# A change to a kernel

A Trainium2 kernel in raw Bass. Each change is traced through the code before it is run; then its result is given, and at the end why.

## The inputs

From the reference program:

~~~python
D_MODEL = 2048
BATCH = 1
SEQ = 256
DEPTH = 1
HEAD_DIM = 128
N_SB_HEADS = 8
N_DSA_HEADS = 8
N_IDX_HEADS = 16
IDX_DIM = 64
ROPE_THETA = 500000.0
ROPE_DIM = HEAD_DIM // 4
IDX_ROPE_DIM = IDX_DIM // 4
MAX_TOPK = 256
D_FF = 5632
CONV_WIDTH = 3
Q_BLOCK = 128
EPS = 1e-6
SB_W = N_SB_HEADS * HEAD_DIM
DSA_W = N_DSA_HEADS * HEAD_DIM
IDX_QW = N_IDX_HEADS * IDX_DIM
IN_SPLITS = (SB_W, SB_W, SB_W, DSA_W, DSA_W, DSA_W, IDX_QW, IDX_DIM, N_IDX_HEADS, D_MODEL, D_MODEL)
IN_COLS = sum(IN_SPLITS)
IN_OFFSETS = tuple(int(v) for v in np.cumsum(IN_SPLITS)[:-1])
kernel_name = "hybrid_stickbreak_dsa_convffn"
_drawn_inputs = setup_inputs
def setup_inputs(seed: int = 0) -> dict:
    key = jax.random.key(seed)
    ks = jax.random.split(key, 13)
    f32 = jnp.float32
    x = jax.random.normal(ks[0], (BATCH, SEQ, D_MODEL), f32)
    positions = jnp.broadcast_to(jnp.arange(SEQ, dtype=jnp.int32), (BATCH, SEQ))
    attn_norm_g = 1.0 + 0.02 * jax.random.normal(ks[1], (D_MODEL,), f32)
    w_in = jax.random.normal(ks[2], (D_MODEL, IN_COLS), f32) * D_MODEL ** -0.5
    q_norm_g = 1.0 + 0.02 * jax.random.normal(ks[3], (HEAD_DIM,), f32)
    k_norm_g = 1.0 + 0.02 * jax.random.normal(ks[4], (HEAD_DIM,), f32)
    w_branch = jax.random.normal(ks[5], (SB_W + DSA_W, D_MODEL), f32) * SB_W ** -0.5
    w_out = jax.random.normal(ks[6], (D_MODEL, D_MODEL), f32) * D_MODEL ** -0.5
    ffn_norm_g = 1.0 + 0.02 * jax.random.normal(ks[7], (D_MODEL,), f32)
    w_up = jax.random.normal(ks[8], (D_MODEL, 2 * D_FF), f32) * D_MODEL ** -0.5
    conv_w = jax.random.normal(ks[9], (CONV_WIDTH, 2 * D_FF), f32) * CONV_WIDTH ** -0.5
    conv_b = 0.01 * jax.random.normal(ks[10], (2 * D_FF,), f32)
    w_down = jax.random.normal(ks[11], (D_FF, D_MODEL), f32) * D_FF ** -0.5
    return {"x": x, "positions": positions, "attn_norm_g": attn_norm_g, "w_in": w_in,
            "q_norm_g": q_norm_g, "k_norm_g": k_norm_g, "w_branch": w_branch, "w_out": w_out,
            "ffn_norm_g": ffn_norm_g, "w_up": w_up, "conv_w": conv_w, "conv_b": conv_b,
            "w_down": w_down}
def setup_inputs(seed=0):
    import zlib
    import numpy as np
    out = dict(_drawn_inputs(seed))
    spreads = {}
    factors = {'attn_norm_g': 3.152, 'q_norm_g': 8.0, 'k_norm_g': 8.0, 'ffn_norm_g': 3.947, 'conv_b': 8.0}
    for name, (base, spread) in spreads.items():
        noise = np.random.default_rng([zlib.crc32(name.encode()), seed]).standard_normal(out[name].shape)
        drawn = base * np.exp(spread * noise) if base else spread * noise
        out[name] = __import__('jax').numpy.asarray(drawn.astype(out[name].dtype))
    for name, factor in factors.items():
        out[name] = (out[name] * factor).astype(out[name].dtype)
    return out
~~~

## The kernel

This version passes the check below. Parts that the changes do not touch are left out, as marked.

~~~python
import math
import numpy as np
import concourse.bass as bass
from concourse import mybir
from contextlib import ExitStack
def hybrid_layer(nc, x, positions, attn_norm_g, w_in, q_norm_g, k_norm_g, w_branch, w_out,
                 ffn_norm_g, w_up, conv_w, conv_b, w_down, out):
    f32 = mybir.dt.float32
    f32r = mybir.dt.float32r
    i32 = mybir.dt.int32
    ACT = mybir.ActivationFunctionType
    ALU = mybir.AluOpType
    AX = mybir.AxisListType
    ds = bass.ds
    P = 128
    S, D = x.shape[1], x.shape[2]
    TH = S // P
    KT = D // P
    HD = 128
    NH = 8
    NI, ID = 16, 64
    FF = w_down.shape[0]
    FT = FF // P
    TOPK = min(256, S // 4)
    EPS = 1e-6
    SCALE = HD ** -0.5
    IDX_SCALE = ID ** -0.5 * NI ** -0.5
    HALF = HD // 4 // 2
    IHALF = ID // 4 // 2
    GRP = 512
    CK = 2
    CPG = KT // CK
    BLOCK = 2 * GRP
    SLOTS = 4
    AHEAD = 3
    NB = 5
    TAIL_AT = 7 * BLOCK
    TAIL = ID + NI
    TAIL_CK = 4
    GATE_AT = TAIL_AT + TAIL
    KEYS = P + S
    C_ROWS = KT // TAIL_CK
    C_HEADS = C_ROWS + NB * 2 * CPG
    C_GATES = C_HEADS + 4 * CPG
    C_BRANCH = C_GATES + 8 * CPG
    C_OUT = C_BRANCH + 4 * CPG
    C_UP = C_OUT + 4 * CPG
    NU = FF // GRP
    C_DOWN = C_UP + NU * 2 * CPG
    for first in (C_ROWS, C_HEADS, C_GATES, C_BRANCH, C_OUT, C_UP, C_DOWN):
        assert first % SLOTS == 0
    NONCAUSAL, TAKEN, MASKED = -1e38, -3e38, -1e30
    ROUND = 1.5 * 2.0 ** 23
    TWO_PI_A, TWO_PI_B = 6.28125, 0.00193500518798828125
    TWO_PI_C = 2 * math.pi - TWO_PI_A - TWO_PI_B
    SIN_MAX = 3.1415925
    FREQS = [float(np.float32(500000.0) ** np.float32(-i / HALF)) for i in range(HALF)]
    ctx = ExitStack()
    with ctx:
        KB = 1024
        ARENA = 206 * KB
        arena = ctx.enter_context(nc.sbuf_tensor("arena", [P, ARENA // 4], f32))
        base = nc.lookup_mloc(arena).addr
        def at(name, shape, offset, dtype=f32):
            assert offset + 4 * int(np.prod(shape)) <= ARENA
            return nc.alloc_sbuf_tensor_at(name, [P, *shape], dtype, offset=base + offset)
        def sem(name):
            return ctx.enter_context(nc.semaphore(name))
# ... lines 69 to 72 left out
        xn = at("xn", [TH, D], 72 * KB)
# ... lines 74 to 112 left out
        rstd2 = at("rstd2", [TH], Z0 + 96)
        top = at("top", [2], Z0 + 128)
        ntop = at("ntop", [2], Z0 + 160)
        psum_e = at("psum_e", [2], Z0 + 192)
        pinv = at("pinv", [2], Z0 + 224)
        sb_scale = at("sb_scale", [1], Z0 + 256)
        ikT = at("ikT", [2, S], 104 * KB)
        iq = at("iq", [TH, 4, ID], 106 * KB)
        iqT = at("iqT", [2, S], 108 * KB)
        relu = [at(f"relu{i}", [2, KEYS], (110 + 3 * i) * KB) for i in range(2)]
        rot_i = at("rot_i", [2, TH, 4, 2 * IHALF], 116 * KB)
        tailT = at("tailT", [S], 125 * KB)
        rows_in = at("rows_in", [6, P], 118 * KB)
        freq = at("freq", [HALF], 121 * KB)
        ang = at("ang", [2, TH, HALF], 121 * KB + 256)
# ... lines 128 to 155 left out
        banks = [ctx.enter_context(nc.psum_tensor(f"bank{i}", [P, 512], f32)) for i in range(8)]
        A, B = banks[:4], banks[4:]
# ... lines 158 to 175 left out
        sin_done = sem("sin_done")
        cos_set = sem("cos_set")
        ss_done = sem("ss_done")
        var_done = sem("var_done")
        inv_done = sem("inv_done")
        rstd_done = sem("rstd_done")
        xn_done = sem("xn_done")
        params_T = sem("params_T")
        params_done = sem("params_done")
        xT_full = sem("xT_full")
        xT_hi = sem("xT_hi")
        xT_lo = sem("xT_lo")
        tailT_half = sem("tailT_half")
# ... lines 189 to 192 left out
        wix_done = sem("wix_done")
        kix_a = sem("kix_a")
        kix_b = sem("kix_b")
        kix_done = sem("kix_done")
        kixT_full = sem("kixT_full")
        ikT_zero = sem("ikT_zero")
        ikT_done = sem("ikT_done")
        score_zero = sem("score_zero")
        iq_rot = sem("iq_rot")
        iq_done = sem("iq_done")
        iqT_full = sem("iqT_full")
        iqT_done = sem("iqT_done")
        sc_full = sem("sc_full")
# ... lines 206 to 285 left out
        def wait_alone(engine, semaphore, value):
            engine.wait_ge(semaphore, value)
            engine.sem_inc(passed, 1)
        def prime(engine, *semaphores):
            for s in semaphores:
                engine.sem_inc(s, 1)
        def wait_full(engine, full, group, count, bank, end):
            if bank < count - 1:
                engine.wait_ge(full, (count - 1) * group + bank + 1)
            else:
                engine.wait_ge(w_used, end)
        @block.sync
        def _(sp):
            def load(slot, dst, src):
                sp.dma_start(dst, src).then_inc(w_landed[slot], 16)
            def load_group(c0, w, step, col, n=CPG, width=GRP, per=CK):
                for j in range(n):
                    wait_alone(sp, lo_done, c0 + j - AHEAD + step)
                    rows = w[j * per * P:(j + 1) * per * P, ds(col, width)]
                    load(j % SLOTS, raw[j % SLOTS][:, :].rearrange("p (k c) -> p k c", k=per),
                         rows.rearrange("(k p) c -> p k c", p=P))
# ... lines 307 to 341 left out
        def _(act):
            def split(c0, step=0, slots=1, width=2 * GRP):
                s = c0 % SLOTS
                act.wait_ge(w_landed[s], 16 * (c0 // SLOTS + 1) + 16 * slots * step)
                if c0 >= SLOTS:
                    act.wait_ge(w_used, c0 - SLOTS + 1 + SLOTS * slots * step)
                act.activation(hi[s][:, 0:width], raw[s][:, 0:width], ACT.Copy)\
                    .then_inc(hi_done, 1)
            def norm_rstd(k):
                act.wait_ge(inv_done, k + 1)
                act.activation(rstd2[:, :], inv2[:, :], ACT.Sqrt).then_inc(rstd_done, 1)
            def transposed_hi(dst, gain, k, kts):
                for kt in kts:
                    act.wait_ge(xT_full, k * KT + kt + 1)
                    act.activation(dst[:, kt, 0:S], B[kt % 4][:, 0:S], ACT.Copy,
                                   scale=params[:, gain + kt:gain + kt + 1]).then_inc(xT_hi, 1)
            prime(act, relu_done)
            for t in range(TH):
# ... lines 360 to 371 left out
                    act.activation(junk[:, t, half * BLOCK:(half + 1) * BLOCK],
                                   y[:, t, half * BLOCK:(half + 1) * BLOCK], ACT.Square,
                                   accum_out=ss[:, t, half:half + 1]).then_inc(ss_done, 1)
            act.wait_ge(params_T, 1)
            act.activation(params[:, :], B[3][:, 0:2 * KT + 8 * FT], ACT.Copy)\
                .then_inc(params_done, 1)
            norm_rstd(0)
            act.wait_ge(rstd_done, 1)
            act.activation(xn[:, 1, 0:GRP], y[:, 1, 0:GRP], ACT.Copy, scale=rstd2[:, 1:2])\
                .then_inc(xn_done, 1)
            split(0, width=TAIL_CK * TAIL)
            act.wait_ge(params_done, 1)
            for c in range(C_ROWS):
                if c + 1 < C_ROWS:
                    split(c + 1, width=TAIL_CK * TAIL)
                transposed_hi(hT, 0, 0, range(TAIL_CK * c, TAIL_CK * (c + 1)))
            for c in range(C_ROWS, C_ROWS + AHEAD):
                split(c)
            act.wait_ge(w_used, C_ROWS)
            act.activation(tailT[0:TAIL, :], A[2][0:TAIL, S:2 * S], ACT.Copy)\
                .then_inc(tailT_half, 1)
            act.wait_ge(angle_done, 1)
            act.activation(trig[:, :, :, :], ang[:, :, :, :], ACT.Sin).then_inc(sin_done, 1)
            def rows_body(b, index):
                for g in range(2):
                    for j in range(CPG):
                        split(C_ROWS + AHEAD + g * CPG + j, b, 2 * CPG // SLOTS)
                        if not index:
                            if (g, j) == (0, 3):
                                act.wait_ge(tail_full, 1)
                                act.activation(tail[:, :, :], B[1][:, 0:TH * TAIL]
                                               .rearrange("p (t c) -> p t c", t=TH),
                                               ACT.Copy).then_inc(tok_done, TH)
                            if (g, j) == (1, 4):
                                act.wait_ge(kixT_full, 1)
                                act.wait_ge(ikT_zero, 1)
                                for h in range(2):
                                    rows = slice(h * ID, (h + 1) * ID)
                                    act.activation(ikT[rows, h, :], B[0][rows, 0:S], ACT.Copy)\
                                        .then_inc(ikT_done, 1)
                            continue
                        if g == 0 and j == 5:
                            act.wait_ge(iqT_full, 1 + b)
                            act.activation(iqT[:, :, :], B[0][:, :], ACT.Copy)\
                                .then_inc(iqT_done, 1)
                        if g == 1 and j in (1, 5):
                            pair = j // 4
                            at0, at1 = (B[1], B[2]) if pair == 0 else (B[3], B[0])
                            act.wait_ge(sc_full, 4 * (b - 1) + 2 * pair + 1)
                            act.activation(relu[pair][:, :, 0:P],
                                           at0[:, 0:2 * P].rearrange("p (h k) -> p h k", h=2),
                                           ACT.Relu).then_inc(relu_done, 1)
                            act.wait_ge(sc_full, 4 * (b - 1) + 2 * pair + 2)
                            act.activation(relu[pair][:, :, P:KEYS],
                                           at1[:, :].rearrange("p (h k) -> p h k", h=2),
                                           ACT.Relu).then_inc(relu_done, 1)
                    for t in range(TH):
                        wait_full(act, tok_full, 2 * b + g, TH, t,
                                  C_ROWS + CPG * (g + 1) + 2 * CPG * b)
                        act.activation(tok[:, ds(NB - 1 - b, 1), t, g * GRP:(g + 1) * GRP],
                                       A[2 * g + t][:, :].unsqueeze(1), ACT.Copy)\
                            .then_inc(tok_done, 1)
# ... lines 434 to 436 left out
            def column_halves(full, done, bank, dst, group, end, tiles=range(4)):
                for ct in tiles:
                    wait_full(act, full, group, 4, ct, end)
                    act.activation(dst[ct][:, :], bank[ct][:, S:2 * S], ACT.Copy).then_inc(done, 1)
            def heads_body(qk, half):
                i = 2 * qk + half
# ... lines 443 to 453 left out
                for r in range(2):
                    act.wait_ge(qn_T, 2 * i + r + 1)
                    act.activation(qkT[:, ds(NH + 2 * i, 2), r * S:(r + 1) * S],
                                   B[r][:, :].rearrange("p (h s) -> p h s", h=2),
                                   ACT.Copy).then_inc(qkT_done, 1)
            act.wait_ge(tok_done, 2 + 4 * NB)
            with act.Fori(0, 2) as qk:
                with act.Fori(0, 2) as half:
                    heads_body(qk, half)
            def gates_body(h):
# ... lines 464 to 489 left out
                for full, done, bank, at_head in ((sb_full, sb_hi, B[2], h),
                                                  (ds_full, ds_hi, B[3], NH + h)):
                    act.wait_ge(full, 1 + h + 1)
                    act.activation(oT[:, ds(at_head, 1), 0:S], bank[:, 0:S].unsqueeze(1),
                                   ACT.Copy).then_inc(done, 1)
            with act.Fori(0, NH) as h:
                gates_body(h)
            def merged_hi(n, ct):
                act.wait_ge(mix_done, 4 * n + ct + 1)
                act.activation(mT[:, ds(4 * n + ct, 1), 0:S], br[0][ct][:, :].unsqueeze(1),
                               ACT.Copy).then_inc(mT_hi, 1)
            def branch_body(n, before):
                for j in range(CPG):
# ... lines 503 to 541 left out
            def gate_half(n, ct):
                wait_full(act, col_full, 16 + n, 4, ct, C_UP + CPG + 2 * CPG * n)
                act.activation(u[0][ct][:, 2:S + 2], A[ct][:, S:2 * S], ACT.Copy)\
                    .then_inc(part_done, 1)
            def val_half(n, ct):
                wait_full(act, bcol_full, 4 + n, 4, ct, C_UP + 2 * CPG + 2 * CPG * n)
                act.activation(u[1][ct][:, 2:S + 2], B[ct][:, S:2 * S], ACT.Copy)\
                    .then_inc(bpart_done, 1)
            def gate_silu(n, ct):
                e = 4 * n + ct
                act.wait_ge(gate_w0, e + 1)
                act.activation(silu[ct][:, :], conv[0][ct % 2][:, :], ACT.Silu,
                               bias=params[:, ds(2 * KT + 3 * 2 * FT + e, 1)])\
                    .then_inc(silu_done, 1)
            def ff_hi(n, ct):
                e = 4 * n + ct
                act.wait_ge(act_done, e + 1)
                act.activation(ffT[:, ds(e, 1), 0:S], conv[1][ct % 2][:, :].unsqueeze(1),
                               ACT.Copy).then_inc(ffT_hi, 1)
            def up_step(n, j):
                if j < 4:
                    val_half(n - 1, j)
                if j in (3, 5, 7, 9):
                    ff_hi(n - 1, (j - 3) // 2)
            def gate_step(n, j):
                if j < 4:
                    gate_half(n, j)
                if j in (3, 5, 7):
                    gate_silu(n, (j - 3) // 2)
                if j == 7:
                    gate_silu(n, 3)
            def up_body(n, before):
                for j in range(2 * CPG):
# ... lines 575 to 581 left out
                    elif j == 7:
                        act.wait_ge(rms_full, 1)
                        act.activation(rms_row[:, :], B[0][:, 0:S], ACT.Copy).then_inc(rms_done, 1)
                    if j >= CPG:
                        gate_step(n, j - CPG)
# ... lines 587 to 589 left out
            LAST = 3 * SLOTS
# ... lines 591 to 600 left out
        def _(dve):
            def split(c0, step=0, slots=1, width=2 * GRP):
                s = c0 % SLOTS
                dve.wait_ge(hi_done, c0 + 1 + SLOTS * slots * step)
                dve.tensor_tensor(lo[s][:, 0:width], raw[s][:, 0:width],
                                  hi[s][:, 0:width].bitcast(f32), ALU.subtract)\
                    .then_inc(lo_done, 1)
            def norm_piece(p, halves):
                cols = slice(p * GRP, (p + 1) * GRP)
                for t in halves:
                    dve.tensor_scalar(xn[:, t, cols], y[:, t, cols], rstd2[:, t:t + 1], None,
                                      ALU.mult).then_inc(xn_done, 1)
            def mean_squares(k, parts):
                dve.wait_ge(ss_done, 2 * TH + 4 * TH * k)
                dve.tensor_reduce(var2[:, :], ss[:, :, 0:parts], AX.X, ALU.add)\
                    .then_inc(var_done, 1)
                dve.wait_ge(var_done, 2 * k + 1)
                dve.tensor_scalar(var2[:, :], var2[:, :], 1.0 / D, EPS, ALU.mult, ALU.add)\
                    .then_inc(var_done, 1)
                dve.wait_ge(var_done, 2 * k + 2)
                dve.reciprocal(inv2[:, :], var2[:, :]).then_inc(inv_done, 1)
            def transposed_lo(dst, gain, k, kts):
                for kt in kts:
                    dve.wait_ge(xT_hi, k * KT + kt + 1)
                    dve.scalar_tensor_tensor(
                        dst[:, kt, S:2 * S], B[kt % 4][:, 0:S],
                        params[:, gain + kt:gain + kt + 1], dst[:, kt, 0:S].bitcast(f32),
                        ALU.mult, ALU.subtract).then_inc(xT_lo, 1)
            prime(dve, score_add, taken_done, sb_done, ds_done)
            steps = [0]
            def then(instruction):
                steps[0] += 1
                instruction.then_inc(trig_step, 1)
                dve.wait_ge(trig_step, steps[0])
# ... lines 635 to 646 left out
            def flat(t):
                return t[:, :, :, :].rearrange("p a b c -> p (a b c)")
            for piece in (TWO_PI_A, TWO_PI_B, TWO_PI_C):
                then(dve.scalar_tensor_tensor(flat(ang), flat(turn), -piece, flat(ang),
                                              ALU.mult, ALU.add))
            then(dve.tensor_scalar(ang[:, 1, :, :], ang[:, 1, :, :], math.pi / 2, None, ALU.add))
            dve.tensor_scalar(flat(ang), flat(ang), SIN_MAX, -SIN_MAX, ALU.min, ALU.max)\
                .then_inc(angle_done, 1)
            dve.wait_ge(const_sel, 2)
            mean_squares(0, 2)
            dve.wait_ge(rstd_done, 1)
            norm_piece(0, [0])
            dve.wait_ge(params_done, 1)
            split(0, width=TAIL_CK * TAIL)
            for c in range(C_ROWS):
                if c + 1 < C_ROWS:
                    norm_piece(c + 1, range(TH))
                    split(c + 1, width=TAIL_CK * TAIL)
                transposed_lo(hT, 0, 0, range(TAIL_CK * c, TAIL_CK * (c + 1)))
            for c in range(C_ROWS, C_ROWS + AHEAD):
                split(c)
            dve.wait_ge(tailT_half, 1)
            dve.tensor_tensor(tailT[0:TAIL, :], A[2][0:TAIL, 0:S], tailT[0:TAIL, :], ALU.add)\
                .then_inc(tailT_done, 1)
            def tables():
                dve.wait_ge(sin_done, 1)
                for r in range(4):
                    for e in range(2):
                        dve.tensor_copy(cos_d[:, r, e * HALF:(e + 1) * HALF], trig[:, 1, r % 2, :])\
                            .then_inc(cos_set, 1)
                        dve.tensor_scalar(sin_d[:, r, e * HALF:(e + 1) * HALF], trig[:, 0, r % 2, :],
                                          (-1.0, 1.0)[e], None, ALU.mult).then_inc(cos_set, 1)
                for e in range(2):
                    dve.tensor_copy(cos_i[:, :, e * IHALF:(e + 1) * IHALF], trig[:, 1, :, 0:HALF:2])\
                        .then_inc(cos_set, 1)
                    dve.tensor_scalar(sin_i[:, :, e * IHALF:(e + 1) * IHALF], trig[:, 0, :, 0:HALF:2],
                                      (-1.0, 1.0)[e], None, ALU.mult).then_inc(cos_set, 1)
            halves = ((0, 0, P), (1, P, KEYS))
            def rows_body(b, index):
                for g in range(2):
                    for j in range(CPG):
                        split(C_ROWS + AHEAD + g * CPG + j, b, 2 * CPG // SLOTS)
                        if not index and (g, j) == (0, 0):
                            tables()
                        if not index and (g, j) == (0, 4):
                            dve.wait_ge(tok_done, TH)
                            dve.tensor_scalar(wix[:, :, :], tail[:, :, ID:TAIL], IDX_SCALE, None,
                                              ALU.mult).then_inc(wix_done, 1)
                        if index and g == 1 and j in (2, 6):
                            pair = j // 4
                            for h in range(2):
                                for t, k0, k1 in halves:
                                    k = 2 * pair + h
                                    dve.wait_ge(relu_done, 1 + 4 * (b - 1) + 2 * pair + t + 1)
                                    dve.wait_ge(score_add, 1 + 8 * (b - 1) + 2 * k + t)
                                    dve.scalar_tensor_tensor(
                                        scores[:, k0:k1], relu[pair][:, h, k0:k1],
                                        wix[:, t, ds(4 * (b - 1) + k, 1)], scores[:, k0:k1],
                                        ALU.mult, ALU.add).then_inc(score_add, 1)
            rows_body(0, False)
            dve.wait_ge(wix_done, 1)
# ... lines 708 to 710 left out
            def column_sums(ready, done, bank, halves_, count, dst, tiles=range(4)):
                for ct in tiles:
                    dve.wait_ge(ready, count + ct + 1)
                    dve.tensor_tensor(dst(ct), bank[ct][:, 0:S].unsqueeze(1),
                                      halves_[ct][:, :].unsqueeze(1), ALU.add).then_inc(done, 1)
            ROUNDS = TOPK // 8 // 4
            def take(i, r):
                for t, k0, k1 in halves:
                    n = 2 * ROUNDS * i + 2 * r + t
                    wait_alone(dve, taken_done, 1 + n)
                    dve.max(best[:, t, :], scores[:, k0:k1]).then_inc(best_done, 1)
                    wait_alone(dve, best_done, n + 1)
                    dve.match_replace(scores[:, k0:k1], best[:, t, :], scores[:, k0:k1], TAKEN)\
                        .then_inc(taken_done, 1)
            def heads_body(qk, half):
                i = 2 * qk + half
                for j in range(CPG):
# ... lines 728 to 737 left out
                    if j == 4:
                        dve.wait_ge(hrstd_done, i + 1)
                        for r in range(4):
                            dve.tensor_tensor(
# ... lines 742 to 744 left out
                                rstd[:, 2 * r:2 * r + 2].unsqueeze(2).to_broadcast([P, 2, HD]),
                                ALU.mult).then_inc(qn_scaled, 1)
                    if j in (3, 5):
                        take(i, j // 4)
# ... lines 749 to 755 left out
            dve.tensor_scalar(bias[:, :], scores[:, :], (NONCAUSAL + TAKEN) / 2, MASKED,
                              ALU.is_gt, ALU.mult).then_inc(bias_raw, 1)
            def gates_body(h):
                for j in range(CPG):
# ... lines 760 to 789 left out
            def merged_lo(n, ct):
                dve.wait_ge(mT_hi, 4 * n + ct + 1)
                dve.tensor_tensor(mT[:, ds(4 * n + ct, 1), S:2 * S],
                                  br[0][ct][:, :].unsqueeze(1),
                                  mT[:, ds(4 * n + ct, 1), 0:S].bitcast(f32), ALU.subtract)\
                    .then_inc(mT_done, 1)
# ... lines 796 to 833 left out
            def u_sum(b, n, ct):
                ready, full_at, done = ((part_done, 64, col_done), (bpart_done, 16, bcol_done))[b]
                dve.wait_ge(ready, full_at + 4 * n + ct + 1)
                dve.tensor_tensor(u[b][ct][:, 2:S + 2], (A, B)[b][ct][:, 0:S],
                                  u[b][ct][:, 2:S + 2], ALU.add).then_inc(done, 1)
            def neighbours(b, n, ct):
                e = 4 * n + ct
                w2, w1, w0 = ((gate_w2, gate_w1, gate_w0), (val_w2, val_w1, val_w0))[b]
                for k, before, done in ((1, w2, w1), (0, w1, w0)):
                    column = 2 * KT + 2 * FT * k + b * FT
                    dve.wait_ge(before, e + 1)
                    dve.scalar_tensor_tensor(conv[b][ct % 2][:, :], u[b][ct][:, k:k + S],
                                             params[:, ds(column + e, 1)], conv[b][ct % 2][:, :],
                                             ALU.mult, ALU.add).then_inc(done, 1)
            def ff_lo(n, ct):
                e = 4 * n + ct
                dve.wait_ge(ffT_hi, e + 1)
                dve.tensor_tensor(ffT[:, ds(e, 1), S:2 * S], conv[1][ct % 2][:, :].unsqueeze(1),
                                  ffT[:, ds(e, 1), 0:S].bitcast(f32), ALU.subtract)\
                    .then_inc(ffT_done, 1)
            def up_step(n, j):
                if j < 4:
                    u_sum(1, n - 1, j)
                if j in (1, 3, 5, 7):
                    neighbours(1, n - 1, j // 2)
                if j in (4, 6, 8, 10):
                    ff_lo(n - 1, (j - 4) // 2)
            def gate_step(n, j):
                if j < 4:
                    u_sum(0, n, j)
                if j % 2:
                    neighbours(0, n, j // 2)
            def up_body(n, before):
                for j in range(2 * CPG):
# ... lines 868 to 872 left out
                    elif j == 2:
                        dve.wait_ge(rstd_done, 2)
                        for t in range(TH):
                            dve.tensor_scalar(diag[:, t, :], ident[:, :], rstd2[:, t:t + 1], None,
                                              ALU.mult).then_inc(diag_done, 1)
                    elif 3 <= j < 7:
                        transposed_lo(h2T, KT, 1, [KT - 4 + j - 3])
# ... lines 880 to 884 left out
            LAST = 3 * SLOTS
# ... lines 886 to 888 left out
            def add_rows(m):
                for t in range(TH):
                    for g in range(2):
                        cols = y[:, t, m * BLOCK + g * GRP:m * BLOCK + (g + 1) * GRP]
                        wait_full(dve, down_full, m, 4, 2 * t + g, C_DOWN + FT * (m + 1))
                        dve.tensor_tensor(cols, A[2 * t + g][:, :], cols, ALU.add)\
                            .then_inc(out_ready, 1)
# ... lines 896 to 909 left out
        def _(pool):
# ... lines 911 to 929 left out
            pool.dma_start(qk_gain[:, 1, :], k_norm_g.partition_broadcast(P))\
                .then_inc(gain_in, 16)
            for i, f in enumerate(FREQS):
                pool.memset(freq[:, i:i + 1], f).then_inc(freq_set, 1)
            pool.memset(one[:, :], 1.0).then_inc(scale_set, 1)
            pool.memset(sb_scale[:, :], SCALE).then_inc(scale_set, 1)
            pool.memset(ikT[:, :, :], 0.0).then_inc(ikT_zero, 1)
            pool.memset(scores[:, :], 0.0).then_inc(score_zero, 1)
            def rotate(dst, src, rot, cos, sin, heads, half, sem_mid, count, sem_end):
                rows = cos.shape[1]
                c = cos[:, :, :].unsqueeze(2).to_broadcast([P, rows, heads, 2 * half])
                s = sin[:, :, :].unsqueeze(2).to_broadcast([P, rows, heads, 2 * half])
                pool.tensor_tensor(rot[:, 0], src(0, 2 * half), c, ALU.mult).then_inc(sem_mid, 1)
                pool.tensor_tensor(rot[:, 1, :, :, 0:half], src(half, 2 * half),
                                   s[:, :, :, 0:half], ALU.mult).then_inc(sem_mid, 1)
                pool.tensor_tensor(rot[:, 1, :, :, half:2 * half], src(0, half),
                                   s[:, :, :, half:2 * half], ALU.mult).then_inc(sem_mid, 1)
                pool.wait_ge(sem_mid, count)
                pool.tensor_tensor(dst, rot[:, 0], rot[:, 1], ALU.add).then_inc(sem_end, 1)
# ... lines 949 to 972 left out
            def gains_body(i):
                pool.wait_ge(qn_scaled, 4 * i + 4)
                for r in range(4):
                    pool.tensor_tensor(
                        qn[:, r, :, :], qn[:, r, :, :],
                        qk_gain[:, r // 2:r // 2 + 1, :].to_broadcast([P, 2, HD]),
                        ALU.mult).then_inc(qn_gain, 1)
                pool.wait_ge(qn_gain, 4 * i + 4)
                rotate(qn[:, :, :, 0:2 * HALF], lambda c0, c1: qn[:, :, :, c0:c1], rot_d, cos_d,
                       sin_d, 2, HALF, qn_rot, 3 * i + 3, qn_done)
            pool.wait_ge(scale_set, 2)
            def stage_sb(h):
                pool.tensor_tensor(sb_k[:, :].unsqueeze(1), qkT[:, ds(h, 1), S:2 * S],
                                   sb_scale[:, :].unsqueeze(1).to_broadcast([P, 1, S]),
                                   ALU.mult).then_inc(staged_qk, 1)
                pool.tensor_copy(sb_q[:, :].unsqueeze(1), qkT[:, ds(h, 1), 0:S])\
                    .then_inc(staged_qk, 1)
            def stage_ds(h):
                pool.tensor_copy(ds_qk[:, :].unsqueeze(1), qkT[:, ds(NH + h, 1), :])\
                    .then_inc(staged_qk, 1)
# ... lines 993 to 1003 left out
            def head_body(h, more):
# ... lines 1005 to 1012 left out
                for t, (k0, k1) in enumerate(((0, P), (P, KEYS))):
                    pool.tensor_scalar(prob[:, k0:k1], prob[:, k0:k1], pinv[:, t:t + 1], None,
                                       ALU.mult).then_inc(prob_done, 1)
                if more:
                    pool.wait_ge(logit_full, h + 1)
# ... lines 1018 to 1051 left out
            def column(first, e):
                return params[:, ds(first + e, 1)].to_broadcast([P, S])
            CONV_B = 2 * KT + 3 * 2 * FT
            def begin(b, n, ct, ready, at_, done):
                e = 4 * n + ct
                if not isinstance(e, int) or e >= 2:
                    pool.wait_ge((silu_done, ffT_done)[b], e - 1)
                pool.wait_ge(ready, at_ + e + 1)
                pool.tensor_tensor(u[b][ct][:, 2:S + 2], u[b][ct][:, 2:S + 2], rms_row[:, :],
                                   ALU.mult).then_inc((gate_scaled, val_scaled)[b], 1)
                pool.wait_ge((gate_scaled, val_scaled)[b], e + 1)
                pool.tensor_tensor(conv[b][ct % 2][:, :], u[b][ct][:, 2:S + 2],
                                   column(2 * KT + 2 * FT * 2 + b * FT, e), ALU.mult)\
                    .then_inc(done, 1)
            def gate_tiles(n):
                for ct in range(4):
                    begin(0, n, ct, col_done, 64, gate_w2)
            def val_tiles(n):
                for ct in range(4):
                    e = 4 * n + ct
                    c = conv[1][ct % 2][:, :]
                    begin(1, n, ct, bcol_done, 16, val_w2)
                    pool.wait_ge(val_w0, e + 1)
                    pool.tensor_tensor(c, c, column(CONV_B + FT, e), ALU.add)\
                        .then_inc(val_bias, 1)
                    pool.wait_ge(val_bias, e + 1)
                    pool.wait_ge(silu_done, e + 1)
                    pool.tensor_tensor(c, c, silu[ct][:, :], ALU.mult).then_inc(act_done, 1)
            pool.wait_ge(rms_done, 1)
            gate_tiles(0)
# ... lines 1082 to 1088 left out
        def _(pe):
            def mm(o, l, r, start, stop):
                return pe.matmul(o, l, r, start=start, stop=stop, skip_group_check=True)
            def rows_chunk(c, slot, src, kts, width, outs, first, last, free, full):
                n = len(kts)
                wh = hi[slot][:, 0:n * width].rearrange("p (k c) -> p k c", k=n)
# ... lines 1095 to 1127 left out
            def transposes(k, kts, src):
                for kt in kts:
                    if kt >= 4:
                        pe.wait_ge(xT_lo, k * KT + kt - 3)
                    for t in range(TH):
                        i = pe.transpose(B[kt % 4][:, t * P:(t + 1) * P],
                                         src[:, t, kt * P:(kt + 1) * P], ident[:, :])
                    i.then_inc(xT_full, 1)
            prime(pe, iqT_full, sb_full, ds_full)
            def keep_warm(count):
                for _ in range(count):
                    pe.transpose(A[0][:, 0:P], ident[:, :], ident[:, :])
# ... lines 1140 to 1143 left out
            for r, (n, at_) in enumerate(((KT, 0), (KT, KT), *((2 * FT, 2 * KT + 2 * FT * k)
                                                               for k in range(4)))):
                i = pe.transpose(B[3][:, at_:at_ + n], rows_in[0:n, r, :], ident[0:n, 0:n])
            i.then_inc(params_T, 1)
            keep_warm(16)
            pe.wait_ge(params_done, 1)
            pe.wait_ge(xn_done, TH)
            transposes(0, range(TAIL_CK), xn)
            for c in range(C_ROWS):
                if c + 1 < C_ROWS:
                    pe.wait_ge(xn_done, TH * (c + 2))
                    transposes(0, range(TAIL_CK * (c + 1), TAIL_CK * (c + 2)), xn)
                pe.wait_ge(xT_lo, TAIL_CK * (c + 1))
                wh = hi[c][:, 0:TAIL_CK * TAIL].rearrange("p (k c) -> p k c", k=TAIL_CK)
                wl = lo[c][:, 0:TAIL_CK * TAIL].rearrange("p (k c) -> p k c", k=TAIL_CK)
                pe.wait_ge(lo_done, c + 1)
                for j in range(TAIL_CK):
# ... lines 1161 to 1164 left out
            def rows_body(b, index):
                for g in range(2):
                    def free(t):
                        if index:
                            pe.wait_ge(tok_done, 2 + 4 * (b - 1) + 2 * g + t + 1)
                    for j in range(CPG):
                        rows_chunk(C_ROWS + g * CPG + j + 1 + 2 * CPG * b, j % SLOTS, hT,
                                   range(CK * j, CK * (j + 1)), GRP,
                                   [(A[2 * g + t], t, 0, GRP) for t in range(TH)], j == 0,
                                   j == CPG - 1, free, tok_full)
                        if not index:
                            if (g, j) == (0, 2):
                                pe.wait_ge(tailT_done, 1)
                                for t in range(TH):
                                    i = pe.transpose(B[1][:, t * TAIL:(t + 1) * TAIL],
                                                     tailT[0:TAIL, t * P:(t + 1) * P],
                                                     ident[0:TAIL, 0:TAIL])
                                i.then_inc(tail_full, 1)
                            if (g, j) == (1, 3):
                                pe.wait_ge(kix_a, 2)
                                pe.wait_ge(kix_done, 1)
                                for t in range(TH):
                                    i = pe.transpose(
                                        B[0][:, t * P:(t + 1) * P],
                                        k_ix[:, t, :, :].rearrange("p e d -> p (e d)"),
                                        ident[:, :])
                                i.then_inc(kixT_full, 1)
                            continue
                        if g == 0 and j == 3:
                            pe.wait_ge(iq_done, 3 * b)
                            pe.wait_ge(relu_done, 1 + 4 * (b - 1))
                            pe.wait_ge(ikT_done, 2)
                            for p2 in range(2):
                                for t in range(TH):
                                    i = pe.transpose(
                                        B[0][:, (2 * p2 + t) * P:(2 * p2 + t + 1) * P],
                                        iq[:, t, 2 * p2:2 * p2 + 2, :]
                                        .rearrange("p h d -> p (h d)"), ident[:, :])
                            i.then_inc(iqT_full, 1)
                        if (g, j) in ((0, 7), (1, 3)):
                            pair = g
                            at0, at1 = (B[1], B[2]) if pair == 0 else (B[3], B[0])
                            pe.wait_ge(iqT_done, b)
                            mm(at0[:, 0:2 * P], iqT[:, pair, 0:P], ikT[:, :, 0:P], True, True)\
                                .then_inc(sc_full, 1)
                            mm(at1[:, :], iqT[:, pair, P:S], ikT[:, :, :], True, True)\
                                .then_inc(sc_full, 1)
            rows_body(0, False)
            with pe.Fori(1, NB) as b:
                rows_body(b, True)
            def heads_body(i):
                def free(ct):
                    pe.wait_ge(col_done, 4 * i - 4 + ct + 1)
                first_group = isinstance(i, int)
                def free0(ct):
                    pe.wait_ge(tok_done, 4 * NB + max(0, ct - 1))
# ... lines 1221 to 1239 left out
            with pe.Fori(0, NH) as h:
                def free_gate(ct):
                    pe.wait_ge(col_done, 16 + 4 * h - 4 + ct + 1)
# ... lines 1243 to 1268 left out
                for bank, v, w, full, ready, done in (
# ... lines 1270 to 1275 left out
                        mm(bank[:, 0:S], v[:, 0, :], w[:, 0:S], True, True)
                        mm(bank[:, P:S], v[:, 1, :], w[:, S:KEYS], False, True).then_inc(full, 1)
            def branch_body(n):
                first_group = isinstance(n, int)
                def free_sb(ct):
                    pe.wait_ge(col_done, 48 + 4 * n - 4 + ct + 1)
                def free_ds(ct):
                    if not first_group:
                        pe.wait_ge(bcol_done, 4 * n - 4 + ct + 1)
# ... lines 1285 to 1298 left out
                    def free_row(t):
                        if m == 0:
                            pe.wait_ge(col_done, 64)
                        else:
                            pe.wait_ge(row_done, 4 * (m - 1) + 2 * g + t + 1)
# ... lines 1304 to 1316 left out
                def free_a(ct):
                    if first_pair:
                        pe.wait_ge(row_done, 6 + max(0, ct - 1))
                    else:
                        pe.wait_ge(col_done, 64 + 4 * n - 4 + ct + 1)
                def free_b(ct):
                    if first_pair:
                        pe.wait_ge(rms_done, 1)
                    else:
                        pe.wait_ge(bcol_done, 16 + 4 * n - 4 + ct + 1)
# ... lines 1327 to 1348 left out
                def free_down(o):
                    if m == 0:
                        pe.wait_ge(col_done, 64 + 4 * NU)
                    else:
                        pe.wait_ge(out_ready, 4 * (m - 1) + o + 1)
# ... lines 1354 to 1360 left out
_INS = ["x", "positions", "attn_norm_g", "w_in", "q_norm_g", "k_norm_g", "w_branch", "w_out",
        "ffn_norm_g", "w_up", "conv_w", "conv_b", "w_down"]
def kernel(**inputs):
# ... lines 1364 to 1367 left out
    for name in _INS:
        a = np.ascontiguousarray(inputs[name])
        arrays[f"in_{name}"] = a
        args.append(nc.dram_tensor(f"in_{name}", a.shape, mybir.dt.from_np(a.dtype),
                                   kind="ExternalInput").ap())
    shape = inputs["x"].shape
    out = nc.dram_tensor("out", shape, mybir.dt.float32, kind="ExternalOutput").ap()
# ... lines 1375 to 1378 left out
~~~

## The check

Each version is built for the chip and then run in the instruction-level simulator with its race detector on. The run must end, and the outputs must be finite and agree with the reference within bounds. A version can fail by a data race, a semaphore race, a deadlock, NaN or inf, wrong values, a read of memory that it has not written, or a refusal by the build. The simulator fills memory that was never written with NaN and refuses most reads of bytes that still belong to an earlier tile.

## Change 1, to the kernel above

~~~diff
--- before.py
+++ after.py
@@ -116,9 +116,11 @@
         psum_e = at("psum_e", [2], Z0 + 192)
         pinv = at("pinv", [2], Z0 + 224)
         sb_scale = at("sb_scale", [1], Z0 + 256)
-        ikT = at("ikT", [2, S], 104 * KB)
+        ikT = at("ikT", [2, S], 104 * KB, f32r)
+        ikT_lo = at("ikT_lo", [2, S], 126 * KB, f32r)
+        iqT_lo = at("iqT_lo", [2, S], 128 * KB, f32r)
         iq = at("iq", [TH, 4, ID], 106 * KB)
-        iqT = at("iqT", [2, S], 108 * KB)
+        iqT = at("iqT", [2, S], 108 * KB, f32r)
         relu = [at(f"relu{i}", [2, KEYS], (110 + 3 * i) * KB) for i in range(2)]
         rot_i = at("rot_i", [2, TH, 4, 2 * IHALF], 116 * KB)
         tailT = at("tailT", [S], 125 * KB)
@@ -196,6 +198,8 @@
         kix_done = sem("kix_done")
         kixT_full = sem("kixT_full")
         ikT_zero = sem("ikT_zero")
+        ikT_hi = sem("ikT_hi")
+        iqT_hi = sem("iqT_hi")
         ikT_done = sem("ikT_done")
         score_zero = sem("score_zero")
         iq_rot = sem("iq_rot")
@@ -375,14 +379,17 @@
             act.wait_ge(params_T, 1)
             act.activation(params[:, :], B[3][:, 0:2 * KT + 8 * FT], ACT.Copy)\
                 .then_inc(params_done, 1)
+            split(0, width=TAIL_CK * TAIL)
             norm_rstd(0)
+            def norm_piece(p):
+                act.activation(xn[:, 1, p * GRP:(p + 1) * GRP], y[:, 1, p * GRP:(p + 1) * GRP],
+                               ACT.Copy, scale=rstd2[:, 1:2]).then_inc(xn_done, 1)
             act.wait_ge(rstd_done, 1)
-            act.activation(xn[:, 1, 0:GRP], y[:, 1, 0:GRP], ACT.Copy, scale=rstd2[:, 1:2])\
-                .then_inc(xn_done, 1)
-            split(0, width=TAIL_CK * TAIL)
             act.wait_ge(params_done, 1)
+            norm_piece(0)
             for c in range(C_ROWS):
                 if c + 1 < C_ROWS:
+                    norm_piece(c + 1)
                     split(c + 1, width=TAIL_CK * TAIL)
                 transposed_hi(hT, 0, 0, range(TAIL_CK * c, TAIL_CK * (c + 1)))
             for c in range(C_ROWS, C_ROWS + AHEAD):
@@ -404,16 +411,16 @@
                                                ACT.Copy).then_inc(tok_done, TH)
                             if (g, j) == (1, 4):
                                 act.wait_ge(kixT_full, 1)
-                                act.wait_ge(ikT_zero, 1)
+                                act.wait_ge(ikT_zero, 2)
                                 for h in range(2):
                                     rows = slice(h * ID, (h + 1) * ID)
                                     act.activation(ikT[rows, h, :], B[0][rows, 0:S], ACT.Copy)\
-                                        .then_inc(ikT_done, 1)
+                                        .then_inc(ikT_hi, 1)
                             continue
                         if g == 0 and j == 5:
                             act.wait_ge(iqT_full, 1 + b)
-                            act.activation(iqT[:, :, :], B[0][:, :], ACT.Copy)\
-                                .then_inc(iqT_done, 1)
+                            act.activation(iqT[:, :, :].rearrange("p a s -> p (a s)"),
+                                           B[0][:, :], ACT.Copy).then_inc(iqT_hi, 1)
                         if g == 1 and j in (1, 5):
                             pair = j // 4
                             at0, at1 = (B[1], B[2]) if pair == 0 else (B[3], B[0])
@@ -605,11 +612,9 @@
                 dve.tensor_tensor(lo[s][:, 0:width], raw[s][:, 0:width],
                                   hi[s][:, 0:width].bitcast(f32), ALU.subtract)\
                     .then_inc(lo_done, 1)
-            def norm_piece(p, halves):
-                cols = slice(p * GRP, (p + 1) * GRP)
-                for t in halves:
-                    dve.tensor_scalar(xn[:, t, cols], y[:, t, cols], rstd2[:, t:t + 1], None,
-                                      ALU.mult).then_inc(xn_done, 1)
+            def norm_piece(p):
+                dve.tensor_scalar(xn[:, 0, p * GRP:(p + 1) * GRP], y[:, 0, p * GRP:(p + 1) * GRP],
+                                  rstd2[:, 0:1], None, ALU.mult).then_inc(xn_done, 1)
             def mean_squares(k, parts):
                 dve.wait_ge(ss_done, 2 * TH + 4 * TH * k)
                 dve.tensor_reduce(var2[:, :], ss[:, :, 0:parts], AX.X, ALU.add)\
@@ -654,13 +659,13 @@
                 .then_inc(angle_done, 1)
             dve.wait_ge(const_sel, 2)
             mean_squares(0, 2)
+            split(0, width=TAIL_CK * TAIL)
             dve.wait_ge(rstd_done, 1)
-            norm_piece(0, [0])
+            norm_piece(0)
             dve.wait_ge(params_done, 1)
-            split(0, width=TAIL_CK * TAIL)
             for c in range(C_ROWS):
                 if c + 1 < C_ROWS:
-                    norm_piece(c + 1, range(TH))
+                    norm_piece(c + 1)
                     split(c + 1, width=TAIL_CK * TAIL)
                 transposed_lo(hT, 0, 0, range(TAIL_CK * c, TAIL_CK * (c + 1)))
             for c in range(C_ROWS, C_ROWS + AHEAD):
@@ -692,6 +697,19 @@
                             dve.wait_ge(tok_done, TH)
                             dve.tensor_scalar(wix[:, :, :], tail[:, :, ID:TAIL], IDX_SCALE, None,
                                               ALU.mult).then_inc(wix_done, 1)
+                        if not index and (g, j) == (1, 4):
+                            dve.wait_ge(ikT_hi, 2)
+                            for h in range(2):
+                                rows = slice(h * ID, (h + 1) * ID)
+                                dve.tensor_tensor(ikT_lo[rows, h, :], B[0][rows, 0:S],
+                                                  ikT[rows, h, :].bitcast(f32), ALU.subtract)\
+                                    .then_inc(ikT_done, 1)
+                        if index and g == 0 and j == 5:
+                            dve.wait_ge(iqT_hi, b)
+                            dve.tensor_tensor(iqT_lo[:, :, :].rearrange("p a s -> p (a s)"),
+                                              B[0][:, :], iqT[:, :, :].bitcast(f32)
+                                              .rearrange("p a s -> p (a s)"),
+                                              ALU.subtract).then_inc(iqT_done, 1)
                         if index and g == 1 and j in (2, 6):
                             pair = j // 4
                             for h in range(2):
@@ -933,7 +951,8 @@
                 pool.memset(freq[:, i:i + 1], f).then_inc(freq_set, 1)
             pool.memset(one[:, :], 1.0).then_inc(scale_set, 1)
             pool.memset(sb_scale[:, :], SCALE).then_inc(scale_set, 1)
-            pool.memset(ikT[:, :, :], 0.0).then_inc(ikT_zero, 1)
+            pool.memset(ikT[:, :, :].bitcast(f32), 0.0).then_inc(ikT_zero, 1)
+            pool.memset(ikT_lo[:, :, :].bitcast(f32), 0.0).then_inc(ikT_zero, 1)
             pool.memset(scores[:, :], 0.0).then_inc(score_zero, 1)
             def rotate(dst, src, rot, cos, sin, heads, half, sem_mid, count, sem_end):
                 rows = cos.shape[1]
@@ -1205,10 +1224,12 @@
                             pair = g
                             at0, at1 = (B[1], B[2]) if pair == 0 else (B[3], B[0])
                             pe.wait_ge(iqT_done, b)
-                            mm(at0[:, 0:2 * P], iqT[:, pair, 0:P], ikT[:, :, 0:P], True, True)\
-                                .then_inc(sc_full, 1)
-                            mm(at1[:, :], iqT[:, pair, P:S], ikT[:, :, :], True, True)\
-                                .then_inc(sc_full, 1)
+                            for out_, q, k in ((at0[:, 0:2 * P], slice(0, P), slice(0, P)),
+                                               (at1[:, :], slice(P, S), slice(0, S))):
+                                mm(out_, iqT[:, pair, q], ikT[:, :, k], True, False)
+                                mm(out_, iqT_lo[:, pair, q], ikT[:, :, k], False, False)
+                                mm(out_, iqT[:, pair, q], ikT_lo[:, :, k], False, True)\
+                                    .then_inc(sc_full, 1)
             rows_body(0, False)
             with pe.Fori(1, NB) as b:
                 rows_body(b, True)
~~~

### Trace

1. Hunks in order.
   - Allocation: `ikT` and `iqT` become f32r. New `ikT_lo` covers 126 to 128 KB and `iqT_lo` 128 to 130 KB; each is 2·256·4 = 2048 bytes.
   - Semaphores: new `ikT_hi` and `iqT_hi`.
   - ACT start: `split(0)` moves ahead of `norm_rstd(0)`. ACT now writes the `t = 1` half of all four `xn` pieces.
   - ACT index path: `ikT_zero` is awaited at 2. The copies increment `ikT_hi` and `iqT_hi`.
   - DVE start: `norm_piece(p)` handles only `t = 0`. `split(0)` moves ahead of the `rstd_done` wait.
   - DVE index path: new subtractions write `ikT_lo` and `iqT_lo` from B[0] and increment `ikT_done` and `iqT_done`.
   - Pool: two memsets through `bitcast(f32)`.
   - PE: three matmuls per score tile in place of one.

2. Space and writers. `tailT` is 1 KB at 125 KB and ends at 126 KB, so `ikT_lo` starts just past it. Lines 69 to 72, 74 to 112 and 128 to 155 are left out, so other tenants of 126 to 130 KB cannot be named. `ikT_lo` is zeroed by Pool in full, and its diagonal halves are then written by DVE. `iqT_lo` is written in full by DVE before each use. No unwritten read shows in the printed lines.

3. Order of the zeroing. ACT waits `act.wait_ge(ikT_zero, 2)`, and each of the two memsets adds 1, so 2 means both. DVE writes `ikT_lo` only after `dve.wait_ge(ikT_hi, 2)`, which two ACT copies raise after that wait. The zeroing of `ikT_lo` therefore precedes DVE's writes through ACT.

4. Does B[0] collide between ACT and DVE at (1, 4)? DVE's wait of 2 needs both ACT reads complete, and these increments ride on the activations themselves. PE overwrites B[0] at (0, 3) of `b = 1` only after `pe.wait_ge(ikT_done, 2)`, now raised by DVE's two subtractions. No bank conflict there.

5. The `iqT` chain for b = 1, 2, 4. ACT waits `iqT_full >= 1 + b` (primed with 1) and makes `iqT_hi = b`; DVE waits `iqT_hi >= b` and makes `iqT_done = b`; PE waits `iqT_done >= b` before the matmuls of (0, 7). Is `iqT_lo` overwritten while the matmuls of `b - 1` read it? Those matmuls precede the transposes of `b` on PE, and the Trainium skill states that matmuls start and complete in program order. `iqT_full` follows them, so DVE's write does too. The pair-1 matmul into B[0] at (1, 3) comes after `iqT_done = b`, hence after both reads of B[0].

6. Matmul groups. The flags are `True, False`, then `False, False`, then `False, True`; only the last increments `sc_full`. One b still gives 2 per pair, 4 in all, matching `4 * (b - 1) + 2 * pair + 2`. Tile 0 uses B[1] (or B[3]) and tile 1 uses B[2] (or B[0]). One group ends before the next starts, and the widths 256 and 512 fit a bank. All four operands are f32r. The zeros reach the f32r buffers through an f32 view; the Trainium skill does not say whether a build check objects to that.

7. Does the new DVE wait at (0, 5) deadlock? ACT at (0, 5) first splits relative chunk 3 + 5 = 8, which needs five chunks used, j = 0 to 4. PE supplies these without `iqT_done`, whose first wait is at j = 7. PE's j = 5 to 7 need splits that DVE issued before its wait. No cycle appears in the printed part; `rows_chunk` is partly left out.

8. The `split(0)` move. Old ACT order: normalise `xn[:, 1, 0:GRP]`, then `split(0)`. Old DVE order: `norm_piece(0, [0])`, `split(0)`, then `norm_piece(1, range(TH))`. DVE's `split(0)` waited `hi_done >= 1`, which ACT raised after its `xn` piece on a strict FIFO queue. So DVE's piece 1 came after ACT's piece 0, and `xn_done = 2` could only mean both halves of piece 0.
   In the new code ACT raises `hi_done` to 1 before its `norm_rstd(0)`, and DVE consumes it before `dve.wait_ge(rstd_done, 1)`. That wait no longer says anything about ACT's `xn` write.

9. Can PE's `pe.wait_ge(xn_done, TH)`, that is 2, be met by other increments?
   - DVE: after `rstd_done >= 1` it issues `norm_piece(0)`, giving +1. It waits `params_done`, which ACT raised before `norm_rstd(0)`. With `c = 0` it goes straight to `norm_piece(1)`, another +1. Only then does `split(1)` wait `hi_done >= 2`.
   - ACT: after `rstd_done` and `params_done` it issues its own `norm_piece(0)` and `norm_piece(1)`, with no wait on DVE between or before them.
   The value 2 can therefore be DVE pieces 0 and 1, or ACT pieces 0 and 1, or one piece 0 from each. In the first case PE transposes `src[:, 1, kt * P:(kt + 1) * P]` while ACT's half of piece 0 is unfinished. In the second, the `t = 0` half has no order.

10. Does a later wait add an order that saves step 9? PE's wait stands before `transposes(0, range(TAIL_CK), xn)`, whose kt = 0 to 3 skip the `xT_lo` wait. Just ahead PE has only the `params_done` wait, which precedes both `xn` writers. Nothing closes it.

11. Later trips. For `c = 0` PE waits 4. DVE's piece 2 follows `split(1)`, so it follows ACT's piece 1. ACT's piece 2 follows only `transposed_hi` of kt 0 to 3, which needs PE's first transposes and no DVE piece 1. So 4 can be ACT pieces 0, 1, 2 plus DVE piece 0: ambiguous again. For the last piece the wait is 8, which needs every one of the eight increments, so that one is sound.

12. Weighing. The index path closes at `pe.wait_ge(iqT_done, b)` and `dve.wait_ge(ikT_hi, 2)`. Two things stay open: the unseen tenants of 126 to 130 KB, and the build's view of the f32 memsets. The fault that the printed lines do show is `xn_done`, raised by two engines with no order between them and awaited at 2 by PE. It arises early in the run and holds whatever the timing, because the missing order is structural. It implies an unordered `xn` read too, but the shared count is the root. The forecast is a semaphore race on `xn_done`.

Verdict before the run: it fails with a semaphore race (chance of passing: 7 in 100).

### Result

The version failed with a semaphore race.

~~~text
SemaphoreRace: PE (I-4750) waits for semaphore $130 xn_done >= 2, which can be met by DVE (I-2642) (incremented it to 1), DVE (I-2644) (incremented it to 2) and also by Activation (I-1272) (incremented it to 3), Activation (I-1273) (incremented it to 4): on hardware the wait may pass after either.
~~~

## Trying a fix

Step 9 found this fault: PE's wait for `xn_done` >= 2 can pass on DVE I-2642 and I-2644, or on Activation I-1272 and I-1273. Each later piece must follow both halves of the previous piece; waits in both `norm_piece` helpers supply that and keep the total of eight.

~~~diff
--- before.py
+++ after.py
@@ -383,4 +383,6 @@
             norm_rstd(0)
             def norm_piece(p):
+                if p:
+                    act.wait_ge(xn_done, TH * p)
                 act.activation(xn[:, 1, p * GRP:(p + 1) * GRP], y[:, 1, p * GRP:(p + 1) * GRP],
                                ACT.Copy, scale=rstd2[:, 1:2]).then_inc(xn_done, 1)
@@ -614,4 +616,6 @@
                     .then_inc(lo_done, 1)
             def norm_piece(p):
+                if p:
+                    dve.wait_ge(xn_done, TH * p)
                 dve.tensor_scalar(xn[:, 0, p * GRP:(p + 1) * GRP], y[:, 0, p * GRP:(p + 1) * GRP],
                                   rstd2[:, 0:1], None, ALU.mult).then_inc(xn_done, 1)
~~~

Counts 2, 4, 6 and 8 now each name both halves of every piece so far, because every later increment is ordered after the counted ones. Each engine issues piece p before it waits for p + 1, and neither piece needs the other's next one, so no cycle forms. The remaining risk is a hidden second fault: an unseen tenant of 126 to 130 KB beside the new low halves. It is moderate. Chance of passing: 77 in 100.

The patched version passed the check.

The run confirms that 2, 4 and 6 now each name one set of increments; the patched version was not run on a chip. The two added waits ran together, so neither is proven alone. The patch cures the fault and keeps the shared work and the early `split(0)`. It gives up letting one engine start its next `xn` piece before the other has finished the current one.

## Why change 1 failed

A wait on a count that two engines raise names finished work only if no other increments can reach that value before the ones it means. The message supplies the rule; the Trainium skill's overview says that engines run in parallel and synchronise only through semaphores. In the passing kernel `hi_done` stood between ACT's single piece and DVE's piece 1. Change 1 moved `split(0)` ahead of the pieces and gave ACT its half of pieces 1 to 3, so each engine could issue piece 1 with no wait for the other's piece 0. On a chip PE could transpose a half of `xn` not yet normalised (not run).

The trace in hindsight. Steps 8 and 9 decided it, and both hold on the order they draw; step 9's first case is the pairing in the message. Its "with no wait on DVE between or before them" is too wide: ACT's `norm_rstd(0)` waits for DVE's `inv_done`, which precedes every `xn` piece and so orders none of them against another. Step 11's sound last wait of 8 recounts as four pieces from each of two engines. The patched version settles, for build and simulator, the doubts of steps 2 and 6: the `f32` memsets and the buffers at 126 to 130 KB are kept and pass. It also settles step 7's deadlock question, which rested partly on the left-out `rows_chunk`, for the simulator.

To carry over. When work is shared out to a second engine that raises the same semaphore, or a split that ordered the two is moved, check that each awaited value can be reached by one set of increments only.
